# A change to a kernel

A Trainium2 kernel in raw Bass. Each change is traced through the code before it is run; then its result is given, and at the end why.

## The inputs

From the reference program:

~~~python
D_MODEL = 2048
BATCH = 1
SEQ = 256
DEPTH = 1
CHUNK = 64
EPS = 1e-6
S5_GROUPS = 32
S5_GROUP_DIM = 16
S5_WIDTH = S5_GROUPS * S5_GROUP_DIM
S5_STATE = 64
S5_DT_MIN = 1e-3
S5_DT_MAX = 1e-1
HG_HEADS = 6
HG_DK = 128
HG_DV = 128
HG_KEY_WIDTH = HG_HEADS * HG_DK
HG_WIDTH = HG_HEADS * HG_DV
ML_HEADS = 4
ML_DH = 192
ML_WIDTH = ML_HEADS * ML_DH
ML_CONV = 4
MIX_WIDTH = S5_WIDTH + HG_WIDTH + ML_WIDTH
N_BRANCH = 3
FFN_DIM = 5632
FFN_CONV = 3
IN_WIDTHS = (S5_WIDTH,
             HG_KEY_WIDTH, HG_KEY_WIDTH,
             HG_WIDTH, HG_WIDTH,
             ML_WIDTH, ML_WIDTH, ML_WIDTH,
             ML_HEADS, ML_HEADS,
             N_BRANCH * D_MODEL)
IN_TOTAL = 12040
_first_inputs = first_inputs
_narrow_inputs = first_inputs
MLA_HEADS = 8
Q_LORA = 512
KV_LORA = 512
QK_NOPE = 128
QK_ROPE = 64
V_DIM = 128
ROPE_THETA = 10000.0
Q_BLOCK = 128
DIL_HEADS = 8
DIL_DIM = 128
DIL_PATTERNS = ((128, 1), (512, 4), (2048, 16))
DIL_BLOCK = 64
N_BRANCH_2 = 2
def setup_inputs(seed=0):
    out = dict(first_inputs(seed))
    for name, value in second_inputs(seed + 1).items():
        if name != "x":
            out[name + "_2"] = value
    return out
def setup_inputs(seed=0):
    import zlib
    import numpy as np
    out = dict(_drawn_inputs(seed))
    spreads = {}
    factors = {'g_mix_2': 8.0,
     'b_gate_2': 8.0,
     'g_cq_2': 8.0,
     'w_uq_2': 8.0,
     'g_ckv_2': 8.0,
     'w_ukv_2': 6.286,
     'g_q_nope_2': 8.0,
     'g_q_rope_2': 8.0,
     'g_k_nope_2': 8.0,
     'g_k_rope_2': 8.0,
     'g_q_dil_2': 64.0,
     'g_k_dil_2': 64.0,
     'w_o_mla_2': 6.285,
     'g_ffn_2': 29.765}
    for name, (base, spread) in spreads.items():
        noise = np.random.default_rng([zlib.crc32(name.encode()), seed]).standard_normal(out[name].shape)
        drawn = base * np.exp(spread * noise) if base else spread * noise
        out[name] = __import__('jax').numpy.asarray(drawn.astype(out[name].dtype))
    for name, factor in factors.items():
        out[name] = (out[name] * factor).astype(out[name].dtype)
    return out
~~~

## The kernel

This version passes the check below. Parts that the changes do not touch are left out, as marked.

~~~python
from contextlib import ExitStack
import numpy as np
import concourse.bass as bass
from concourse import mybir
F32 = mybir.dt.float32
R32 = mybir.dt.float32r
I32 = mybir.dt.int32
ALU = mybir.AluOpType
ACT = mybir.ActivationFunctionType
AX = mybir.AxisListType
P = 128
T = 256
TB = T // P
D = 2048
KT = D // P
EPS = 1e-6
RING = 4
UNIT = KT * P
AHEAD = 2
S5_TILES = 4
S5_STATES = 16
S5_STEPS = 8
S5_SIDE = 16
S5_ROWS = 32
HG = 6
ML = 4
ML_DH = 192
ML_TILES = 6
FF = 5632
FF_TILES = FF // P
DOWN = FF_TILES // 4
W_SHIFT = 960
LATE = 12
SPLIT_UP = 34
HEADS = 8
SLOPES = [2.0 ** -(h + 1) for h in range(HEADS)]
MASKED = -1e30
TWO_PI = 2 * np.pi
PI_HI, PI_MID = 6.28125, 0.0019350051879882812
PI_LO = TWO_PI - PI_HI - PI_MID
ROUND = 1.5 * 2 ** 23
PI_IN = 3.1415925
VEC = [("mix_norm", 16), ("final_norm", 16), ("ffn_norm", 16), ("g_mix", 16), ("g_ffn", 16),
       ("b_gate", 32), ("ffn_conv", 4 * 88), ("ml_conv", 5 * 6), ("s5_d", 4), ("b_glu", 4), ("hg_lb", 6),
       ("hg_norm", 6), ("ml_norm", 6), ("g_cq", 4), ("g_ckv", 4), ("g_q_nope", 1), ("g_k_nope", 1),
       ("g_q_rope", 2), ("g_k_rope", 2), ("g_q_dil", 1), ("g_k_dil", 1), ("lam_re", 16), ("lam_im", 16),
       ("log_dt", 16), ("b_ig", 1), ("b_fg", 1)]
VAT, _n = {}, 0
for _name, _w in VEC:
    VAT[_name] = _n
    _n += _w
VCOLS = _n
U0, CX0, F0, O0, Q0, OG0 = 0, 4, 10, 16, 22, 28
M_TILES = 34
PIECES = []
for _h in range(ML):
    _j = 3 * (_h // 2)
    PIECES.append([(_j, 0, 128, 0), (_j + 1, 0, 64, 128)] if _h % 2 == 0
                  else [(_j + 1, 64, 128, 0), (_j + 2, 0, 128, 64)])
# ... lines 60 to 66 stand in the diff
    return (2, c - 2 * KT) if c >= 2 * KT else ((1 if c < 20 else 0), c - KT)
def gate_tile(c):
    for first, last, at in ((0, 20, 62), (20, 38, 28), (38, 46, 82), (46, 48, 90)):
        if first <= c < last:
            return at + c - first
GATE_TILE = {gate_of(c): gate_tile(c) for c in range(GATES)}
WHOLE2 = 3
SPLIT2 = IN2 + GATES2 + TOKENS2
class Count:
    def __init__(self, sem):
        self.sem, self.base, self.i, self.per, self.k = sem, 0, None, 0, 0
    def add(self, n=1):
        self.k += n
    def value(self):
        if self.i is None or self.per == 0:
            return self.base + self.k
        return self.i * self.per + (self.base + self.k)
    def enter(self, i, per):
        self.base, self.k, self.i, self.per = self.base + self.k, 0, i, per
    def leave(self, rounds):
        assert self.k == self.per, (self.k, self.per)
        self.base, self.k, self.i, self.per = self.base + self.per * rounds, 0, None, 0
class Units:
    def __init__(self, landed, rounded, lowered, consumed, drained):
        self.pos = 0
        self.landed, self.rounded, self.lowered, self.consumed, self.drained = (
            [Count(s) for s in sems] for sems in (landed, rounded, lowered, consumed, drained))
    def next(self, drained=True, split=False):
        s = self.pos % RING
        self.pos += 1
        self.landed[s].add(16)
        before, free = self.consumed[s].value(), self.drained[s].value()
        self.consumed[s].add()
        if split:
            self.rounded[s].add()
            self.lowered[s].add()
        if drained:
            self.drained[s].add()
        return s, self.landed[s].value(), before, self.consumed[s].value(), free
    def enter(self, i, turns=1, drained=1, split=0):
        self.turns = turns
        for counts, per in ((self.landed, 16), (self.rounded, split), (self.lowered, split),
                            (self.consumed, 1), (self.drained, drained)):
            for c in counts:
                c.enter(i, per * turns)
# ... lines 112 to 116 left out
        for _ in range(n):
# ... lines 118 to 131 left out
def build(nc, t, out):
    with ExitStack() as ctx:
# ... lines 134 to 142 left out
        vec = sb("vec", [P, VCOLS])
        cst = sb("cst", [P, 3, P])
        pick = sb("pick", [P, 3, 2 * HEADS - 1])
        w_if = sb("w_if", [P, KT, 32 + ML])
        ones = sb("ones", [P, P])
        acol = sb("acol", [P, TB, ML])
        lb = sb("lb", [P, 4, HG])
# ... lines 150 to 157 left out
        arena = sb("arena", [P, ARENA])
# ... lines 159 to 169 left out
        in2 = [part[:, k] for part, n in ((in2_early, 8), (in2_mid, 3), (in2_next, 1), (in2_late, KT - LATE))
# ... lines 171 to 175 left out
        u_high = alias("u_high", arena_base, [P, S5_TILES, T], 127)
# ... lines 177 to 183 left out
        ups = [part[:, k] for part in (up_early, up_late) for k in range(8)]
        acts_both = alias("acts_both", arena_base, [P, 2, FF_TILES, T], 0)
        acts_low, acts_high = acts_both[:, 0], acts_both[:, 1]
        MT = tiles(0, M_TILES)
        VN = arena[:, 34 * T:46 * T].rearrange("p (b h c) -> p b h c", b=TB, c=P)
        W = 94 * T
        CONV, CA, QH, KH = tiles(78 * T, 6), MT[:, CX0:CX0 + 6], tiles(W + 6 * T, 6), tiles(W + 12 * T, 6)
        rows = arena[0:ML, W + 18 * T:W + 24 * T].rearrange("p (k t) -> p k t", t=T)
        MB, TH = tiles(W + 24 * T, 4), tiles(W + 28 * T, 4)
        PM = arena[:, W:W + 6 * T].rearrange("p (h c) -> p h c", h=ML)
        HH, MSQ = CA, QH
        HK, HPR, HX1 = tiles(W, 6), tiles(W + 6 * T, 6), tiles(W + 12 * T, 6)
        HX0, HF, HQ = MT[:, CX0:CX0 + 6], MT[:, F0:F0 + 6], MT[:, Q0:Q0 + 6]
        PD = tiles(W + 18 * T, 6)
        PO = arena[:, W + 24 * T:W + 27 * T].rearrange("p (h c) -> p h c", h=HG)
# ... lines 199 to 205 left out
        c_re, c_im, c_new, c_tmp = (arena[:, a * T:(a + 2) * T].rearrange("p (n c) -> p n c", c=S5_ROWS)
# ... lines 207 to 244 left out
        hmask_landed, band_landed, x_stored = sem("hmask_landed"), sem("band_landed"), sem("x_stored")
        ones_set = sem("ones_set")
        dve_chain, act_chain = sem("dve_chain"), sem("act_chain")
        norm_squared, norm_summed = sem("norm_squared"), sem("norm_summed")
        norm_mean, norm_rooted, norm_done = sem("norm_mean"), sem("norm_rooted"), sem("norm_done")
        norm_rows, norm_spread = sem("norm_rows_ready"), sem("norm_rows_spread")
# ... lines 251 to 259 left out
        hg_x, hg_scored, hg_taken, hg_out, hg_kept = (sem("hg_x"), sem("hg_scored"), sem("hg_taken"),
# ... lines 261 to 264 left out
        s5_fed, s5_in, s5_states = sem("s5_fed"), sem("s5_input_turned"), sem("s5_states")
        s5_c_made = sem("s5_output_matrix_made")
        s5_pre, s5_gelu = sem("s5_pre"), sem("s5_gelu")
        s5_gate, s5_done = sem("s5_gate"), sem("s5_done")
        s5_b_landed, s5_c_landed, s5_out = sem("s5_b_landed"), sem("s5_c_landed"), sem("s5_out")
# ... lines 270 to 292 left out
        def v(name, n=0, rows_=P):
            c = VAT[name] + n
            return vec[0:rows_, c:c + 1]
        def all_tiles(sq, n):
            return [[(ones[:], sq[:, k]) for k in range(n)]]
        def picked(h, part=0):
            return pick[:, part, HEADS - 1 - h:2 * HEADS - 1 - h]
# ... lines 300 to 306 left out
        NORMS = [
            X_NORM,
            dict(src=HH, sq=MSQ, rows=ML, n=ML_DH, groups=[
                [(picked(h, 1 + a // 64 if b - a < P else 0), MSQ[:, k]) for k, a, b, _ in PIECES[h]]
                for h in range(ML)]),
            dict(src=HO, sq=HSQ, rows=HG, groups=each_tile(HSQ, HG), n=P),
# ... lines 313 to 332 left out
        def _(sp):
            units = Units(landed, rounded, lowered, consumed, drained)
            gains = VAT["mix_norm"] + KT
# ... lines 336 to 349 left out
            sp.dma_start(vec[:, 0:gains], t["vec"][:, 0:gains]).then_inc(gain_landed, 16)
# ... lines 351 to 355 left out
            sp.dma_start(vec[:, gains:], t["vec"][:, gains:]).then_inc(vec_landed, 16)
# ... lines 357 to 361 left out
            sp.dma_start(hmask, t["hmask"]).then_inc(hmask_landed, 16)
# ... lines 363 to 378 left out
            for part in range(2):
                for half in range(2):
                    c = slice(half * 4 * ML_DH, (half + 1) * 4 * ML_DH)
                    load_half(t["w_qk"][part][:, c], 4 * ML_DH, after=[part, part + 2])
# ... lines 383 to 388 left out
            sp.wait_ge(norm_done, 3)
            sp.dma_start(s5_c, t["s5_c"]).then_inc(s5_c_landed, 16)
# ... lines 391 to 436 left out
        def _(pe):
# ... lines 438 to 563 left out
            casts = [0]
            def spread_rows():
                rows_ = NORMS[norm[0] - 1]["rows"]
                casts[0] += 1
                pe.wait_ge(norm_rows, casts[0])
                for h in range(rows_):
                    last = mm(bank[4 + h // 2][:, h % 2], spread(h, P), xrs[:])
                last.then_inc(norm_spread, 1)
            def rows_back():
                pe.wait_ge(norm_done, norm[0])
            def banks_back():
                pe.wait_ge(norm_mean, norm[0])
            def turn_factor(factor):
                for b in range(TB):
                    c = slice(b * ML, (b + 1) * ML)
                    last = mm(bank[RING + 1][:, 1, c], factor[0:ML, b * P:(b + 1) * P], ident[0:ML, 0:ML])
# ... lines 580 to 620 left out
            pe.wait_ge(norm_done, 1)
# ... lines 622 to 627 left out
            for k in range(KT):
                last = mm(bank[7][0:32 + ML, 0], w_if[:, k], hT[:, k], k == 0, k == KT - 1)
# ... lines 630 to 651 left out
            for part in range(2):
                if part:
                    pe.wait_ge(qk_ready, 1)
                for h in range(ML):
                    if h % 2 == 0:
                        s = take_half()
                    for o, q0, q1, e in PIECES[h]:
                        for n, (k, _, _, _) in enumerate(PIECES[h]):
# ... lines 660 to 668 left out
            for b in range(TB):
                mm(bank[4][:, 0, b * ML:(b + 1) * ML], rows[:, 2, b * P:(b + 1) * P], ident[0:ML, 0:ML])
            for h in range(ML):
                last = mm(bank[5 + h // 2][:, h % 2], spread(h, ML), rows[:, 3])
# ... lines 673 to 676 left out
            for h in range(ML):
                last = mm(bank[5 + h // 2][:, h % 2], spread(h, ML), rows[:, 5])
# ... lines 679 to 681 left out
            for h in range(ML):
                for b in range(TB):
                    for n, (k, p0, p1, _) in enumerate(PIECES[h]):
                        last = mm(bank[4 + h][:, b, b * P:T], KH[p0:p1, k, b * P:(b + 1) * P],
                                  QH[p0:p1, k, b * P:T], n == 0, n == 1)
                last.then_inc(ml_scored, 1)
            gate()
            pe.wait_ge(ml_p, ML)
            for h in range(ML):
# ... lines 691 to 696 left out
            for h in range(ML):
                for k, p0, p1, e in PIECES[h]:
                    c = h * ML_DH + e
                    mm(bank[4 + k // 2][p0:p1, k % 2], vals[:, 0, c:c + p1 - p0], PM[:, h, 0:T], True, False)
                    last = mm(bank[4 + k // 2][p0:p1, k % 2, P:T], vals[:, 1, c:c + p1 - p0],
# ... lines 702 to 709 left out
            for lvl in range(9):
                pe.wait_ge(hg_x, lvl + 1)
                if lvl:
                    pe.wait_ge(hg_taken, lvl)
                X = [HX0, HX1][lvl % 2]
                for h in range(HG):
                    if lvl == 8:
                        last = mm(bank_row[4 + h // 4][:, h % 4 * P:(h % 4 + 1) * P], X[:, h, 0:P], X[:, h, P:T])
                    else:
                        for b in range(TB):
                            c = slice(b * P, (b + 1) * P)
                            last = mm(bank[4 + h // 2][:, h % 2, c], (X if lvl else HK)[:, h, c],
                                      (X if lvl else HQ)[:, h, c])
                last.then_inc(hg_scored, 1)
                if lvl < 8:
                    gate()
            pe.wait_ge(hg_taken, 9)
            for h in range(HG):
                mm(bank[4 + h // 2][:, h % 2, 0:P], VN[:, 0, h], PD[:, h, 0:P])
                mm(bank[4 + h // 2][:, h % 2, P:T], VN[:, 0, h], PO[:, h], True, False)
                last = mm(bank[4 + h // 2][:, h % 2, P:T], VN[:, 1, h], PD[:, h, P:T], False, True)
            last.then_inc(hg_out, 1)
            gate()
            sum_squares()
            gate()
            spread_rows()
            gate()
            rows_back()
            def s5_feed(f):
                if f:
                    pe.wait_ge(s5_in, f)
                for part in range(2):
                    c = (4 * (f // 2) + 2 * part + f % 2) * P
                    for n in range(4):
                        r = slice(S5_ROWS * n, S5_ROWS * (n + 1))
                        last = mm(bank[4 + n][:, part], s5_b[r, c:c + P], MT[r, U0 + f])
                last.then_inc(s5_fed, 1)
            def s5_output(f):
                pe.wait_ge(s5_states, f + 1)
                if f == 0:
                    pe.wait_ge(s5_c_made, 1)
                else:
                    pe.wait_ge(s5_pre, f)
                for n in range(4):
                    o = bank[0][S5_ROWS * n:S5_ROWS * (n + 1)]
                    mm(o[:, 0], c_new[:, 4 * f + n], SR[:, n])
                for n in range(4):
                    o = bank[0][S5_ROWS * n:S5_ROWS * (n + 1)]
                    mm(o[:, 1], c_new[:, 4 * f + n], tmp_r[:, n], True, False)
                    mm(o[:, 1], c_im[:, 4 * f + n], SI[:, n], False, False)
                    last = mm(o[:, 1], c_im[:, 4 * f + n], tmp_i[:, n], False, True)
                last.then_inc(s5_out, 1)
            pe.wait_ge(norm_done, 3)
            pe.wait_ge(s5_b_landed, 16)
# ... lines 764 to 773 stand in the diff
            pe.wait_ge(s5_gelu, 1)
            for f in range(S5_TILES):
                if f % 2 == 0:
                    s = take_half()
                for k in range(S5_TILES):
                    c = (f % 2 * S5_TILES + k) * P
                    last = mm(bank[4 + f // 2][:, f % 2], half_raw[:, s, c:c + P], GA[:, k], k == 0, k == 3)
                if f % 2:
                    last.then_inc(half_consumed[s], 1)
            y = [(u_high[:, k], y_low[:, U0 + k]) for k in range(4)]
            for m, at in enumerate((Q0, O0)):
                y += [(y_high[:, 6 * m + k], y_low[:, at + k]) for k in range(6)]
            def branches(first):
                def body(s):
# ... lines 788 to 794 stand in the diff
                return body
            unit_split(branches(True))
            for j in range(3):
                unit_split(branches(False))
            rounds_split(3, branches(False))
            merged_out(out_both)
            raw_unit(lambda waits: project_pairs(ups, waits))
            for j in range(3):
                unit_split(project_pairs(ups))
            rounds_split(21, project_pairs(ups))
            down(0)
            raw_unit(lambda waits: project_pairs(in2, waits), second=True)
            unit_split(project_pairs(in2))
            rounds_split(2, project_pairs(in2))
            banks_back()
            rows_back()
            turn_factor(in2_rs)
            rounds_split(4, project_pairs(in2))
            for g in range(GATES2):
                unit_split(project_pairs(in2))
                if g in (4, 10):
                    banks_back()
                if g in (17, 24):
                    rows_back()
                if g in (0, 4, 10, 17, 24):
                    sum_squares()
                if g in (14, 21):
                    spread_rows()
            tokens(True, in2_high, in2_low)
            tokens(False, in2_high, in2_low)
            def latent(src):
                def body(s, at):
                    for o in range(4):
                        for k in range(4):
                            c = (o * 4 + k) * P
                            last = mm(bank[at + o // 2][:, o % 2], ring[:, s, c:c + P], src[:, k], k == 0, k == 3)
                    return last
                return body
            def latent_tokens(s, at):
                for b in range(TB):
                    for k in range(4):
                        last = mm(bank_row[at + b], CKV[:, k, b * P:(b + 1) * P],
                                  ring[:, s, k * 512:(k + 1) * 512], k == 0, k == 3)
                return last
            latent_slots = []
            def latent_unit(j, body):
# ... lines 841 to 847 left out
            pe.wait_ge(norm_done, N_CKV + 1)
# ... lines 849 to 856 left out
            def scores(i):
# ... lines 858 to 860 left out
                if h == HEADS:
                    pe.wait_ge(norm_done, N_KD + 1)
                if h == 0:
                    pe.wait_ge(norm_done, N_KN + 1)
# ... lines 865 to 906 left out
            for i in range(2 * HEADS):
# ... lines 908 to 920 left out
                if i == 0:
                    pe.wait_ge(norm_done, N_KN + 1)
# ... lines 923 to 944 left out
        def _(act):
# ... lines 946 to 949 left out
            def link(ins):
                ins.then_inc(act_chain, 1)
                chain.add()
                act.wait_ge(act_chain, chain.value())
# ... lines 954 to 980 left out
            def tokens(dst, g, split, factor=None, first=False):
# ... lines 982 to 988 left out
                for b in range(TB):
                    A(dst[:, b, 4 * g:4 * g + 4].rearrange("p h c -> p (h c)"), bank_row[banks[b]],
                      ACT.Copy, scale=1.0 if factor is None else factor[:, b, 0:1]).then_inc(drained[banks[b]], 1)
# ... lines 992 to 1045 left out
            def square():
                n = NORMS[norm[0]]
                norm[0] += 1
                act.wait_ge(norm_done, norm[0] - 1)
# ... lines 1050 to 1077 left out
            for j in range(10):
# ... lines 1079 to 1081 left out
                if j == 1:
                    act.wait_ge(vec_landed, 16)
                    c = VAT["log_dt"]
                    A(s5c[:, 0], vec[:, c:c + S5_STATES], ACT.Exp).then_inc(s5_fn, 1)
                if j == 8:
# ... lines 1087 to 1089 left out
                    A(lb[:, 1], lb[:, 0], ACT.Exp).then_inc(lb_exp, 1)
# ... lines 1091 to 1094 left out
            link(A(acol[:], bank[RING + 1][:, 1, 0:TB * ML].rearrange("p (b h) -> p b h", h=ML), ACT.Copy))
            for g in range(3):
                tokens(VN, g, True, acol)
            def apply(n, function):
                s, _, _, _, free = units.next()
                act.wait_ge(drained[s], free + 1)
                A(MT[:, n], MT[:, n], function).then_inc(mix_done, 1)
# ... lines 1102 to 1152 left out
            A(acol[:], bank[4][:, 0, 0:TB * ML].rearrange("p (b h) -> p b h", h=ML), ACT.Copy)
# ... lines 1154 to 1162 left out
            for h in range(ML):
# ... lines 1164 to 1190 left out
            for c in range(19, GATES_FED):
                round_gate()
                gate(c)
            act.wait_ge(s5_out, S5_TILES)
            act.wait_ge(norm_done, 3)
            for m, at in enumerate((Q0, O0)):
                A(y_high[:, 6 * m:6 * m + 6], MT[:, at:at + 6], ACT.Copy).then_inc(y_rounded, 1)
            round_gate()
            gate(GATES_FED)
            act.wait_ge(s5_pre, S5_TILES)
            A(GA, GA, ACT.Gelu_apprx_tanh).then_inc(s5_gelu, 1)
            for c in range(GATES_FED + 1, GATES - 1):
# ... lines 1203 to 1209 left out
            for f in range(S5_TILES):
                last = A(MT[:, U0 + f], bank[4 + f // 2][:, f % 2], ACT.Sigmoid, bias=v("b_glu", f))
            last.then_inc(s5_gate, 1)
            round_weights(UNIT)
            act.wait_ge(s5_done, 1)
            A(u_high[:], MT[:, U0:U0 + S5_TILES], ACT.Copy).then_inc(y_rounded, 1)
# ... lines 1216 to 1226 left out
            def pair_round(i, cols, late, first=False):
                for j in range(2):
                    round_weights(cols[2 * j])
                    if first and j == 0:
                        root()
                        act.wait_ge(norm_done, norm[0])
# ... lines 1233 to 1276 left out
            for u in range(IN2 + GATES2):
# ... lines 1278 to 1280 left out
                if u == 14:
                    act.wait_ge(factor_turned, 2)
                    link(A(acol[:], bank[RING + 1][:, 1, 0:TB * ML].rearrange("p (b h) -> p b h", h=ML), ACT.Copy))
# ... lines 1284 to 1294 left out
                if g == 8:
                    act.wait_ge(norm_done, N_CKV + 1)
# ... lines 1297 to 1336 left out
            act.wait_ge(norm_done, N_QR + 1)
# ... lines 1338 to 1385 left out
        def _(dve):
# ... lines 1387 to 1390 left out
            M, ADD, SUB, MAX, MIN = ALU.mult, ALU.add, ALU.subtract, ALU.max, ALU.min
            def link(ins):
                ins.then_inc(dve_chain, 1)
                chain.add()
                dve.wait_ge(dve_chain, chain.value())
            def stt(o, a, s, b, op0=M, op1=M, **kw):
                return V.scalar_tensor_tensor(out=o, in0=a, scalar=s, in1=b, op0=op0, op1=op1, **kw)
            def tt(o, a, b, op=M):
                return V.tensor_tensor(o, a, b, op)
            ahead = Units(landed, rounded, lowered, consumed, drained)
            def lower_weights(cols):
                s, _, _, _, _ = ahead.next(False, split=True)
                dve.wait_ge(rounded[s], ahead.rounded[s].value())
                tt(w_low[:, s, 0:cols], ring[:, s, 0:cols], w_high[:, s, 0:cols].bitcast(F32), SUB)\
# ... lines 1405 to 1427 left out
            casts = [0]
            def row_factors():
                n = NORMS[norm[0]]
                norm[0] += 1
                casts[0] += 1
                dve.wait_ge(norm_summed, norm[0])
                ms, rs, tmp = xms[0:n["rows"]], xrs[0:n["rows"]], xtmp[0:n["rows"]]
                V.tensor_scalar(ms, bank[4][0:n["rows"], 0], 1.0 / n["n"], EPS, M, ADD).then_inc(norm_mean, 1)
                dve.wait_ge(norm_rooted, norm[0])
                link(V.reciprocal(rs, rs))
                link(tt(tmp, ms, rs))
                link(tt(tmp, tmp, rs))
                link(V.tensor_scalar(tmp, tmp, -0.5, 1.5, M, ADD))
                tt(rs, rs, tmp).then_inc(norm_rows, 1)
            def factor(h):
                return bank[4 + h // 2][:, h % 2]
# ... lines 1444 to 1451 left out
            for k in range(KT):
                dve.wait_ge(start_rounded, k + 1)
                stt(mix_low[:, k], xT[:, k], v("mix_norm", k), mix_high[:, k].bitcast(F32), M, SUB)\
# ... lines 1455 to 1470 left out
            V.tensor_copy(xtmp[:, 0:1], xrs[:, 0:1]).then_inc(norm_done, 1)
            c = VAT["lam_re"]
            lr, li = vec[:, c:c + S5_STATES], vec[:, c + S5_STATES:c + 2 * S5_STATES]
            dt_, e_, th, kk, r1, kc, r2, mag, sn, cs, den, cr, ci, nci, t1, am1 = (s5c[:, j] for j in range(16))
            zr, zi = s5c[:, 2], s5c[:, 3]
            def reduced(o, k, shift):
                link(V.tensor_scalar(k, th, 1.0 / TWO_PI, shift / TWO_PI, M, ADD))
                link(V.tensor_scalar(k, k, ROUND, None, ADD))
                link(V.tensor_scalar(k, k, ROUND, None, SUB))
                link(stt(o, k, -PI_HI, th, M, ADD))
                link(stt(o, k, -PI_MID, o, M, ADD))
                link(stt(o, k, -PI_LO, o, M, ADD))
                link(V.tensor_scalar(o, o, shift, PI_IN, ADD, MIN))
                return V.tensor_scalar(o, o, -PI_IN, None, MAX)
            def unit_modulus(re, im):
                link(tt(den, re, re))
                link(tt(t1, im, im))
                link(tt(den, den, t1, ADD))
                link(V.tensor_scalar(den, den, -0.5, 1.5, M, ADD))
                link(tt(re, re, den))
                link(tt(im, im, den))
# ... lines 1492 to 1496 left out
            def s5_angles_shifted():
                reduced(r2, kc, float(np.pi / 2)).then_inc(s5_arg, 1)
                c = VAT["hg_lb"]
                tt(lb[:, 0], vec[:, c:c + HG], vec[:, c:c + HG], SUB).then_inc(lb_arg, 1)
            def hg_bounds():
                dve.wait_ge(lb_exp, 1)
                link(V.reciprocal(lb[:, 2], lb[:, 1]))
                link(tt(lb[:, 2], lb[:, 2], lb[:, 1]))
                link(tt(lb[:, 0], lb[:, 2], lb[:, 2], SUB))
                link(V.tensor_scalar(lb[:, 1], lb[:, 0], -1.0, 1.0, M, ADD))
# ... lines 1507 to 1513 left out
            def s5_power(k):
# ... lines 1515 to 1517 left out
                link(tt(b[:, 0], b[:, 0], t1, SUB))
                link(stt(b[:, 1], a[:, 0], 2.0, a[:, 1]))
                unit_modulus(b[:, 0], b[:, 1])
            def s5_table(j, k):
# ... lines 1522 to 1526 left out
                re, im = powers[:, 2 * j, :, 0:d], powers[:, 2 * j + 1, :, 0:d]
# ... lines 1528 to 1530 left out
                link(tt(to_re, re, cw))
                link(tt(tmp[:, :, 0:d], im, sw))
                link(tt(to_re, to_re, tmp[:, :, 0:d], SUB))
                link(tt(to_im, re, sw))
                link(tt(tmp[:, :, 0:d], im, cw))
                link(tt(to_im, to_im, tmp[:, :, 0:d], ADD))
            def s5_input_factors():
# ... lines 1538 to 1548 left out
                link(tt(ci, ci, t1, SUB))
                link(tt(ci, ci, den))
                link(V.tensor_scalar(nci, ci, -1.0, None, M))
            def ml_conv(k):
                x, o = MT[:, CX0 + k], CONV[:, k]
                w = [v("ml_conv", 5 * k + j) for j in range(5)]
                link(V.tensor_scalar(o, x, w[3], w[4], M, ADD))
                for j in range(1, 4):
                    last = stt(o[:, j:], x[:, 0:T - j], w[3 - j], o[:, j:], M, ADD)
# ... lines 1558 to 1560 left out
            def empty(u):
# ... lines 1562 to 1564 left out
                tt(MT[:, n], bank[s + RING if u < RING else s][:, 0], xrs[:]).then_inc(drained[s], 1)
            MIX = 46
            for u in range(MIX):
# ... lines 1568 to 1591 left out
                if u >= MIX - KT:
                    k = u - (MIX - KT)
                    stt(hT[:, k], xT[:, k], v("mix_norm", k), xrs[:]).then_inc(h_normed, 1)
# ... lines 1595 to 1598 left out
            def lower_gate():
                for half in range(2):
                    s, _, _, _, _ = half_units.next(False, split=True)
                    dve.wait_ge(half_rounded[s], half_units.rounded[s].value())
                    tt(half_low[:, s], half_raw[:, s], half_high[:, s].bitcast(F32), SUB).then_inc(half_lowered[s], 1)
            dve.wait_ge(if_summed, 1)
            link(V.tensor_scalar(rows[:, 2], bank[7][0:ML, 0], v("b_ig", 0, ML), None, ADD))
            link(V.tensor_scalar(rows[:, 3], bank[7][32:32 + ML, 0], v("b_fg", 0, ML), None, ADD))
            stt(rows[:, 0], rows[:, 3], -1.0, rows[:, 3], M, MAX).then_inc(rows_abs, 1)
            link(V.tensor_scalar(rows[:, 3], rows[:, 3], 0.0, None, MIN))
            for q in range(RING):
                k = slice(4 * q, 4 * q + 4)
                dve.wait_ge(h_rounded, q + 1)
                tt(h_low[:, k], hT[:, k], h_high[:, k].bitcast(F32), SUB).then_inc(h_lowered, 1)
            dve.wait_ge(rows_log, 1)
            link(tt(rows[:, 3], rows[:, 3], rows[:, 0], SUB))
            link(V.memset(rows[:, 4], 1.0))
            link(V.tensor_tensor_scan(rows[:, 1], rows[:, 4], rows[:, 3], 0.0, M, ADD))
            link(tt(rows[:, 2], rows[:, 2], rows[:, 1], SUB))
            link(V.tensor_tensor_scan(rows[:, 3], rows[:, 2], rows[:, 2], 0.0, MAX, MAX))
            tt(rows[:, 4], rows[:, 1], rows[:, 3], ADD).then_inc(rows_ready, 1)
            lower_gate()
            lower_gate()
            dve.wait_ge(qk_ready, 2)
            dve.wait_ge(cast_taken, 1)
            for h in range(ML):
                V.tensor_scalar(PM[:, h, 0:T], MB[:, h], acol[:, 0, h:h + 1], 0.0, SUB, MAX)
                V.tensor_scalar(PM[:, h, T:], MB[:, h, P:], acol[:, 1, h:h + 1], 0.0, SUB, MAX).then_inc(ml_arg, 1)
            lower_gate()
            def s5_turn(f, part):
                four = slice(4 * f, 4 * f + 4)
                size = [P, 4, S5_SIDE, S5_SIDE]
                lo_c, lo_s = (powers[:, j, four].rearrange("p n (o a) -> p n o a", o=1).broadcast_to(size)
                              for j in (0, 1))
                hi_c, hi_s = (powers[:, j, four].rearrange("p n (a o) -> p n a o", o=1).broadcast_to(size)
                              for j in (2, 3))
                c4, s4, t4 = (x.rearrange("p n (a b) -> p n a b", b=S5_SIDE) for x in (*turns[f], tiles((4 if f else 74) * T, 4)))
                if part == 0:
                    link(tt(c4, hi_c, lo_c))
                    link(tt(t4, hi_s, lo_s))
                    link(tt(c4, c4, t4, SUB))
                else:
                    link(tt(s4, hi_c, lo_s))
                    link(tt(t4, hi_s, lo_c))
                    link(tt(s4, s4, t4, ADD))
            s5_turn(0, 0)
            s5_turn(0, 1)
            lower_gate()
            dve.wait_ge(cst_landed, 48)
            for h in range(ML):
                dve.wait_ge(ml_exp, h + 1)
                dve.wait_ge(ml_scored, h + 1)
                link(tt(PM[:, h, 0:T], PM[:, h, 0:T], bank[4 + h][:, 0]))
                link(tt(PM[:, h, T:], PM[:, h, T:], bank[4 + h][:, 1, P:]))
                for at in (0, T):
                    last = tt(PM[:, h, at:at + P], PM[:, h, at:at + P], causal)
                last.then_inc(ml_p, 1)
            lower_gate()
            dve.wait_ge(cast_taken, 2)
            dve.wait_ge(ml_den, 1)
            for j in range(2):
                th = TH[:, 2 * j:2 * j + 2]
                link(stt(th, bank[4 + j][:], -1.0, th, M, MAX))
                last = tt(th, bank[4 + j][:], th, MAX)
                if j == 0:
                    link(last)
            last.then_inc(ml_den_taken, 1)
            dve.wait_ge(ml_den_taken, 1)
            lower_gate()
            V.reciprocal(TH, TH).then_inc(ml_rden, 1)
            dve.wait_ge(ml_rden, 1)
            dve.wait_ge(ml_num, 1)
            for h in range(ML):
                for k, p0, p1, _ in PIECES[h]:
# ... lines 1673 to 1697 stand in the diff
                B = 1 << (lvl - 1)
                X = [HX0, HX1][lvl % 2]
                if lvl >= 3:
                    dve.wait_ge(hg_scored, lvl - 1)
                x, q, k, pf, pr = (halves(a, B) for a in (X, HQ, HK, HF, HPR))
                tt(x[:, :, 1], q[:, :, 1], pf[:, :, 1])
                tt(x[:, :, 0], k[:, :, 0], pr[:, :, 0]).then_inc(hg_x, 1)
                if B < P:
# ... lines 1706 to 1713 stand in the diff
                    V.tensor_copy(PO[:, 0:4].rearrange("p h c -> p (h c)"), bank_row[4])
                    V.tensor_copy(PO[:, 4:6].rearrange("p h c -> p (h c)"), bank_row[5][:, 0:2 * P]).then_inc(hg_taken, 1)
                else:
                    m = hmask[:, lvl:lvl + 1].broadcast_to([P, 4, P])
                    for j in range(3):
# ... lines 1719 to 1728 stand in the diff
            dve.wait_ge(norm_spread, casts[0])
            for h in range(HG):
                last = stt(HO[:, h], HO[:, h], v("hg_norm", h), factor(h))
            link(last)
# ... lines 1733 to 1747 stand in the diff
                tt(GA[:, f], GA[:, f], bank[0][:, 1], SUB).then_inc(s5_pre, 1)
            for f in range(S5_TILES):
                turn_c, turn_s = turns[f]
                if f:
                    s5_turn(f, 0)
# ... lines 1753 to 1759 stand in the diff
                tt(tmp_i, turn_s, late[:, :, 1])
                tt(SI, turn_c, late[:, :, 1]).then_inc(s5_in, 1)
                dve.wait_ge(s5_in, f + 1)
                lower_gate()
# ... lines 1764 to 1770 stand in the diff
                    V.tensor_tensor_scan(tmp_r[:, n], m, SR[:, n], 0.0, M, ADD)
                    last = V.tensor_tensor_scan(tmp_i[:, n], m, SI[:, n], 0.0, M, ADD)
                link(last)
                lower_gate()
                link(tt(SR, turn_c, tmp_r))
# ... lines 1776 to 1788 stand in the diff
                    .then_inc(y_lowered, 1)
            for c in range(GATES):
                units.drained[2 * c % RING + 1].add()
            lower_weights(UNIT)
            dve.wait_ge(s5_gate, 1)
            tt(MT[:, U0:U0 + 4], MT[:, U0:U0 + 4], GA).then_inc(s5_done, 1)
            lower_weights(UNIT)
            dve.wait_ge(y_rounded, 3)
            tt(y_low[:, U0:U0 + S5_TILES], MT[:, U0:U0 + S5_TILES], u_high[:].bitcast(F32), SUB).then_inc(y_lowered, 1)
            merges = [0]
            def merge(pair, third, high, low, split):
                base = merges[0]
                merges[0] += 1
                if not split:
                    ahead.skip(units.pos + KT - ahead.pos, False)
                def lower_merged(n):
                    dve.wait_ge(merged_rounded, KT * base + n + 1)
                    tt(low[:, n], out_sum[:, n], high[:, n].bitcast(F32), SUB).then_inc(merged_lowered, 1)
                for n in range(KT):
                    s, _, _, there, free = units.next()
                    if split or n >= KT - AHEAD:
                        lower_weights(UNIT)
                    if n > 1:
                        lower_merged(n - 2)
                    if n == KT - 1:
                        lower_merged(n - 1)
                    dve.wait_ge(consumed[s], there)
                    two = pair(n)
                    gated = tt(two, two, bank[s][:])
                    if third:
                        gated.then_inc(dve_chain, 1)
                        chain.add()
                        gated = tt(third(n), third(n), bank[RING + s][:, 0])
                    link(gated)
                    last = tt(out_sum[:, n], two[:, 0], two[:, 1], ADD)
                    if third:
                        link(last)
                        last = tt(out_sum[:, n], out_sum[:, n], third(n), ADD)
                    last.then_inc(drained[s], 1)
                    if n == KT - 1:
                        dve.wait_ge(drained[s], free + 1)
                lower_merged(KT - 1)
            raws = [0]
            def lower_raw(n, high, low, gain):
                dve.wait_ge(raw_rounded, KT * raws[0] + n + 1)
                stt(low, xT[:, n], gain, high.bitcast(F32), M, SUB).then_inc(raw_lowered, 1)
# ... lines 1835 to 1861 left out
            def raw_root():
                rs = reciprocal_root()
                V.tensor_copy(xtmp[:, 0:1], rs[:, 0:1]).then_inc(norm_done, 1)
                dve.wait_ge(norm_done, norm[0])
# ... lines 1866 to 1918 left out
            c2, c3 = VAT["final_norm"], VAT["g_mix"]
            tt(s5c[:, 0], vec[:, c2:c2 + KT], vec[:, c3:c3 + KT]).then_inc(gains_made, 1)
# ... lines 1921 to 1923 left out
            def convolved(n, half, o, s):
                def w(c):
                    return vec[:, bass.ds(n * 4 + (VAT["ffn_conv"] + c), 1)]
# ... lines 1927 to 1933 left out
                link(stt(o[:, 1:], x[:, 0:T - 1], w(1), o[:, 1:], M, ADD))
                last = stt(o[:, 2:], x[:, 0:T - 2], w(0), o[:, 2:], M, ADD)
# ... lines 1936 to 1962 left out
            def feed_forward(made, links):
# ... lines 1964 to 1980 left out
                for part in (slice(SPLIT_UP, FF_TILES - 2), slice(FF_TILES - 2, FF_TILES)):
                    acts.add()
                    dve.wait_ge(acts_rounded, acts.value())
                    tt(acts_low[:, part], ACTS[:, part], acts_high[:, part].bitcast(F32), SUB)\
# ... lines 1985 to 2000 left out
            V.tensor_copy(xtmp[:, 0:1], final_rs[:, 0:1]).then_inc(norm_done, 1)
# ... lines 2002 to 2004 left out
            link(stt(xms[:], bank[5][:, 0], 1.0 / D, xms[:], M, M))
# ... lines 2006 to 2013 left out
            V.tensor_copy(xtmp[:, 0:1], in2_rs[:, 0:1]).then_inc(norm_done, 1)
# ... lines 2015 to 2018 left out
            dve.wait_ge(norm_done, norm[0])
# ... lines 2020 to 2031 left out
            def root_step():
# ... lines 2033 to 2042 left out
                casts[0] += 1
                tt(rs, rs, tmp).then_inc(norm_rows, 1)
                dve.wait_ge(norm_rows, casts[0])
            def latent_step(src, gain):
                root = root_step()
                for k in range(4):
                    last = stt(src[:, k], src[:, k], v(gain, k), root[:, 0])
                last.then_inc(norm_done, 1)
                dve.wait_ge(norm_done, norm[0])
            def heads_step(x, gain):
                dve.wait_ge(norm_spread, casts[0])
                for j in range(HEADS // 2):
                    last = stt(x[:, 2 * j:2 * j + 2], x[:, 2 * j:2 * j + 2], v(gain), bank[4 + j][:])
                last.then_inc(norm_done, 1)
                dve.wait_ge(norm_done, norm[0])
            def key_step():
                root = root_step()
                for half in range(2):
                    last = stt(KR[:, half], KR[:, half], v("g_k_rope", half), root[:, 0])
                last.then_inc(norm_done, 1)
                dve.wait_ge(norm_done, norm[0])
# ... lines 2064 to 2071 left out
            for u in range(WHOLE2, IN2):
# ... lines 2073 to 2077 left out
                if 6 <= u < 6 + KT:
                    k = u - 6
                    link(stt(xT[:, k], xT[:, k], v("final_norm", k), final_rs))
# ... lines 2081 to 2104 left out
            def rope(x1, x2, n):
# ... lines 2106 to 2110 left out
                link(tt(x1, a, b, SUB))
# ... lines 2112 to 2118 left out
            for half in range(2):
                for g in range(2):
                    k = 2 * half + g
                    last = stt(QR[:, k], QR[:, k], v("g_q_rope", half), root[:, g])
            link(last)
            rope(QR[:, 0:2], QR[:, 2:4], 2).then_inc(norm_done, 1)
# ... lines 2125 to 2129 left out
            def lower_output(i):
# ... lines 2131 to 2135 left out
                tt(low, y, high.bitcast(F32), SUB).then_inc(y2_lowered, 1)
            def prepare(i):
# ... lines 2138 to 2146 left out
                link(stt(e, s[:], P ** -0.5, BS[h % 2], M, ADD))
                link(V.tensor_reduce(m[:, 0:2], e, axis=AX.X, op=MAX))
                V.tensor_scalar(m[:, 2:4], m[:, 0:2], -1.0, None, M).then_inc(at_max, 1)
            def share(i):
                h, e, m = HEAD_ORDER[i], ES[i % 2], small[:, i % 2]
                dve.wait_ge(at_exp, i + 1)
                if h >= HEADS:
                    for b in range(TB):
                        last = stt(e[:, b], e[:, b], 1.0, band[:, 2 + b], M, M, accum_out=m[:, 4 + b:5 + b])
# ... lines 2156 to 2224 left out
def host_layout(g):
# ... lines 2226 to 2234 left out
    qk = np.zeros((2, P, ML, 2, ML_DH), np.float32)
    for h in range(ML):
        for n, (_, lo, hi, e) in enumerate(PIECES[h]):
            for part in range(2):
                qk[part, lo:hi, h, n] = g["ml_w_qk"][0][h, e:e + hi - lo, part * ML_DH:(part + 1) * ML_DH]
    a["w_qk"] = qk.reshape(2, P, 8 * ML_DH)
    s5b = np.zeros((P, 2, S5_TILES, P), np.float32)
    s5c = np.zeros((P, 2, S5_STATES, S5_ROWS), np.float32)
    for part in range(2):
        b = g[("s5_b_re", "s5_b_im")[part]][0]
        c = g[("s5_c_re", "s5_c_im")[part]][0]
        for q in range(32):
            f, s = 16 * (q % 8), 64 * (q % 2)
            s5b[f:f + 16, part, q // 8, s:s + 64] = b[q].T
            s5c[s:s + 64, part, q // 2, f % S5_ROWS:f % S5_ROWS + 16] = c[q].T
# ... lines 2250 to 2272 left out
    vec = np.zeros((P, VCOLS), np.float32)
    def put(name, cols, rows=P):
        vec[0:rows, VAT[name]:VAT[name] + cols.shape[1]] = cols
# ... lines 2276 to 2289 left out
    put("ml_norm", columns(g["ml_norm"][0]))
# ... lines 2291 to 2299 left out
    put("b_ig", g["ml_b_ig"][0].reshape(ML, 1), ML)
    put("b_fg", g["ml_b_fg"][0].reshape(ML, 1), ML)
    a["vec"] = vec
# ... lines 2303 to 2316 left out
    for lvl in range(1, 8):
        B = 1 << (lvl - 1)
        s, q = i[:, None], i[None]
        hm[:, lvl] = (s // (2 * B) == q // (2 * B)) & (s // B % 2 == 0) & (q // B % 2 == 1)
# ... lines 2321 to 2334 left out
~~~

## The check

Each version is built for the chip and then run in the instruction-level simulator with its race detector on. The run must end, and the outputs must be finite and agree with the reference within bounds. A version can fail by a data race, a semaphore race, a deadlock, NaN or inf, wrong values, a read of memory that it has not written, or a refusal by the build. The simulator fills memory that was never written with NaN and refuses most reads of bytes that still belong to an earlier tile.

## Change 1, to the kernel above

~~~diff
--- before.py
+++ after.py
@@ -60,7 +60,7 @@
 HEAD_ORDER = [8, 9, 10, 0, 11, 1, 12, 2, 13, 3, 14, 4, 15, 5, 6, 7]
 IN2, GATES2, TOKENS2 = 26, 32, 8
 GATES, HALF = 48, UNIT // 2
-GATES_FED = 44
+GATES_FED = 42
 def gate_of(c):
     if c < KT:
         return (0 if c < 4 else 1), c
@@ -764,10 +764,10 @@
             s5_feed(0)
             for c in range(19, GATES_FED):
                 gate()
-                if c in (21, 26, 33):
-                    s5_feed({21: 1, 26: 2, 33: 3}[c])
-                if c in (24, 31, 38):
-                    s5_output({24: 0, 31: 1, 38: 2}[c])
+                if c in (21, 26, 32):
+                    s5_feed({21: 1, 26: 2, 32: 3}[c])
+                if c in (23, 29, 35):
+                    s5_output({23: 0, 29: 1, 35: 2}[c])
             s5_output(3)
             for c in range(GATES_FED, GATES):
                 gate()
@@ -788,7 +788,6 @@
                     for o, lo, hi in ((bank[s][:, 1], 4, 10), (bank[RING + s][:, 0], 10, 16), (bank[s][:, 0], 0, 4)):
                         if first:
                             pe.wait_ge(y_lowered, 3 if lo == 0 else 2)
-                            pe.wait_ge(s5_gate, 1)
                         for k in range(lo, hi):
                             last = mm3(o, s, k, *y[k], k == lo, k == hi - 1)
                     return last
@@ -1673,25 +1672,6 @@
                     last = tt(HH[p0:p1, k], bank[4 + k // 2][p0:p1, k % 2], TH[p0:p1, h])
             last.then_inc(ml_h, 1)
             lower_gate()
-            for h in range(HG):
-                last = (V.tensor_scalar(HF[:, h], HF[:, h], lb[:, 1, h:h + 1], lb[:, 0, h:h + 1], M, ADD))
-            link(last)
-            V.tensor_scalar(HK, HF, -1.0, 1.0, M, ADD).then_inc(hg_x, 1)
-            V.memset(PD, 0.0)
-            row_factors()
-            lower_gate()
-            dve.wait_ge(norm_spread, casts[0])
-            for h in range(ML):
-                for k, p0, p1, _ in PIECES[h]:
-                    c = VAT["ml_norm"] + k
-                    last = stt(HH[p0:p1, k], HH[p0:p1, k], vec[p0:p1, c:c + 1], factor(h)[p0:p1])
-            link(last)
-            tt(MT[:, O0:O0 + 6], HH, MT[:, O0:O0 + 6]).then_inc(norm_done, 1)
-            dve.wait_ge(norm_done, 2)
-            lower_gate()
-            link(V.memset(HPR, 1.0))
-            dve.wait_ge(hg_x, 1)
-            dve.wait_ge(hmask_landed, 16)
             def halves(ap, B):
                 return ap.rearrange("p k t -> p (k t)").rearrange("p (n two b) -> p n two b", two=2, b=B)
             def meet(lvl):
@@ -1706,8 +1686,25 @@
                     n = [P, HG * T // (2 * B), B]
                     link(tt(pr[:, :, 0], pr[:, :, 0], pf[:, :, 1, B - 1:B].broadcast_to(n)))
                     link(tt(pf[:, :, 1], pf[:, :, 1], pf[:, :, 0, B - 1:B].broadcast_to(n)))
+            for h in range(HG):
+                last = (V.tensor_scalar(HF[:, h], HF[:, h], lb[:, 1, h:h + 1], lb[:, 0, h:h + 1], M, ADD))
+            link(last)
+            V.tensor_scalar(HK, HF, -1.0, 1.0, M, ADD).then_inc(hg_x, 1)
+            V.memset(PD, 0.0)
+            link(V.memset(HPR, 1.0))
+            dve.wait_ge(hg_x, 1)
             meet(1)
-            meet(2)
+            row_factors()
+            lower_gate()
+            dve.wait_ge(norm_spread, casts[0])
+            for h in range(ML):
+                for k, p0, p1, _ in PIECES[h]:
+                    c = VAT["ml_norm"] + k
+                    last = stt(HH[p0:p1, k], HH[p0:p1, k], vec[p0:p1, c:c + 1], factor(h)[p0:p1])
+            link(last)
+            tt(MT[:, O0:O0 + 6], HH, MT[:, O0:O0 + 6]).then_inc(norm_done, 1)
+            dve.wait_ge(norm_done, 2)
+            dve.wait_ge(hmask_landed, 16)
             for lvl in range(9):
                 dve.wait_ge(hg_scored, lvl + 1)
                 if lvl == 8:
@@ -1719,10 +1716,11 @@
                         last = V.copy_predicated(PD[:, 2 * j:2 * j + 2].rearrange("p k (b c) -> p (k b) c", c=P), m,
                                                  bank_row[4 + j].rearrange("p (k c) -> p k c", c=P))
                     last.then_inc(hg_taken, 1)
-                if 1 <= lvl <= 6:
+                if lvl <= 6:
                     meet(lvl + 2)
                 if lvl < 8:
                     lower_gate()
+            lower_gate()
             lower_gate()
             row_factors()
             lower_gate()
@@ -1733,15 +1731,17 @@
             tt(HQ, HO, MT[:, OG0:OG0 + 6]).then_inc(norm_done, 1)
             dve.wait_ge(norm_done, 3)
             lower_gate()
-            def s5_output_matrix():
+            def s5_output_matrix(part):
                 re, im = (x.rearrange("p (n o) -> p n o", o=1).broadcast_to([P, S5_STATES, S5_ROWS]) for x in (cr, ci))
-                dve.wait_ge(s5_c_landed, 16)
-                link(tt(c_new, c_re, re))
-                link(tt(c_tmp, c_im, im))
-                link(tt(c_new, c_new, c_tmp, SUB))
-                link(tt(c_tmp, c_re, im))
-                link(tt(c_im, c_im, re))
-                tt(c_im, c_im, c_tmp, ADD).then_inc(s5_c_made, 1)
+                if part == 0:
+                    dve.wait_ge(s5_c_landed, 16)
+                    link(tt(c_new, c_re, re))
+                    link(tt(c_tmp, c_im, im))
+                    link(tt(c_new, c_new, c_tmp, SUB))
+                else:
+                    link(tt(c_tmp, c_re, im))
+                    link(tt(c_im, c_im, re))
+                    tt(c_im, c_im, c_tmp, ADD).then_inc(s5_c_made, 1)
             def s5_kept(f):
                 dve.wait_ge(s5_out, f + 1)
                 link(stt(GA[:, f], MT[:, U0 + f], v("s5_d", f), bank[0][:, 0], M, ADD))
@@ -1753,7 +1753,6 @@
                     lower_gate()
                     s5_turn(f, 1)
                     lower_gate()
-                    s5_kept(f - 1)
                 dve.wait_ge(s5_fed, f + 1)
                 tt(tmp_r, turn_s, late[:, :, 0])
                 tt(SR, turn_c, late[:, :, 0])
@@ -1764,7 +1763,9 @@
                 link(tt(SR, SR, tmp_i, ADD))
                 link(tt(SI, SI, tmp_r, SUB))
                 if f == 0:
-                    s5_output_matrix()
+                    s5_output_matrix(0)
+                else:
+                    s5_kept(f - 1)
                 lower_gate()
                 for n in range(4):
                     m = mag[:, 4 * f + n:4 * f + n + 1].broadcast_to([P, T])
@@ -1776,13 +1777,14 @@
                 link(tt(SI, turn_s, tmp_r))
                 link(tt(tmp_r, turn_s, tmp_i))
                 tt(tmp_i, turn_c, tmp_i).then_inc(s5_states, 1)
+                dve.wait_ge(s5_states, f + 1)
+                if f == 0:
+                    s5_output_matrix(1)
                 lower_gate()
-                dve.wait_ge(s5_states, f + 1)
-                if f > 1:
-                    lower_gate()
-            s5_kept(S5_TILES - 1)
             for c in range(GATES_FED, GATES):
                 lower_gate()
+                if c == GATES_FED + 1:
+                    s5_kept(S5_TILES - 1)
             for m, at in enumerate((Q0, O0)):
                 dve.wait_ge(y_rounded, m + 1)
                 tt(y_low[:, at:at + 6], MT[:, at:at + 6], y_high[:, 6 * m:6 * m + 6].bitcast(F32), SUB)\
~~~

### Trace

1. The diff in order.
- `GATES_FED` 44→42: the split point of the gate loops on three engines.
- PE: `s5_feed(3)` moves from gate 33 to 32, and `s5_output` 0/1/2 from gates 24/31/38 to 23/29/35.
- PE: `pe.wait_ge(s5_gate, 1)` leaves `branches(True)`, which writes `bank[s]` and `bank[RING + s]`.
- DVE: the HF/HK/PD block, `V.memset(HPR, 1.0)` and `meet(1)` now stand before `row_factors()`. `meet(2)` enters the level loop. One `lower_gate()` moves from before `meet(1)` to after the loop. The `hmask_landed` wait moves down to just before the loop.
- DVE: `s5_output_matrix` is split in two (`c_new`, `c_im`, `c_tmp`, `s5_c_made`).
- DVE: `s5_kept` moves (`bank[0]`, `GA`, `s5_pre`), and the extra `lower_gate()` for f > 1 goes.

2. Gate totals on DVE, numbering the calls L0 up. L0 and L1 follow `rows_ready`, L2 `ml_arg`, L3 `s5_turn`, L4 `ml_p`, L5 `ml_den_taken`, L6 `ml_h`, L7 `row_factors()`. The level loop gives L8..L15. L16 and L17 follow it, L18 follows the second `row_factors()`, and L19 follows `norm_done` 3. State tile f=0 gives L20..L23, f=1 L24..L29, f=2 L30..L35, f=3 L36..L41. `range(42, 48)` gives L42..L47. That is 48 calls = `GATES`. The old split was 24 + 4 and the new one is 22 + 6, both 28. The counts agree.

3. Does the S5 schedule on PE lock against DVE? PE gate c needs L(c).
- `s5_feed(1)` follows gate 21 and waits for `s5_in` 1, which comes before L20. DVE then waits for `s5_fed` 2 after L25, which PE reaches at gate 21.
- `s5_output(0)` follows gate 23. `s5_states` 1 and `s5_c_made` 1 both come before L23, because `s5_output_matrix(1)` stands before that call.
- `s5_kept(0)` sits between L26 and L27 and needs `s5_out` 1, which PE reaches after gate 23.
- Middle trip: `s5_feed(2)` after gate 26 has `s5_in` 2 from before L26. `s5_output(1)` after gate 29 has `s5_states` 2 before L29 and `s5_pre` 1 before L27. `s5_kept(1)`, between L32 and L33, then finds `s5_out` 2.
- Last trip: `s5_feed(3)` after gate 32 has `s5_in` 3 before L32. `s5_output(2)` after gate 35 has `s5_pre` 2. `s5_kept(2)` lies after L38. `s5_output(3)` follows gate 41, with `s5_states` 4 before L41 and `s5_pre` 3 before L39.
- `s5_kept(3)` follows L43 and needs `s5_out` 4, which needs only L41.
No cycle appears between PE and DVE.

4. ACT waits for `s5_out` 4 after its loop to 41, then does one `round_gate()`, `gate(42)` and the wait on `s5_pre` 4. That needs L43, so gate 43 must be rounded by then. The printed tail ends its loop at `GATES - 1`, which fits rounding one gate ahead: the `round_gate()` beside `gate(GATES_FED)` would then be gate 43's. The opening rounds are left out, so this is consistent but not proved. No deadlock is shown.

5. Level loop: does `meet` read or write too early? `meet(lvl + 2)` at lvl=0 is `meet(2)`, which writes HX0. HX0 is `MT[:, CX0:CX0 + 6]`, the same as `CA`, which is HH. The last HH read is `tt(MT[:, O0:O0 + 6], HH, ...)`, followed by `dve.wait_ge(norm_done, 2)` before the loop. HH is closed. `meet(1)` uses `[HX0, HX1][1]` = HX1 at W+12T, the old KH, whose readers finished before `ml_num`. At lvl=6, `meet(8)` waits for `hg_scored` 7, already met. PE at lvl 1 waits for `hg_x` 2 and `hg_taken` 1, neither of which depends on its own gate 9. `hmask_landed` still precedes the first masked copy. These close.

6. What else is at the moved HPR? The views are `HK, HPR, HX1 = tiles(W, 6), tiles(W + 6 * T, 6), tiles(W + 12 * T, 6)` and `CONV, CA, QH, KH = ..., tiles(W + 6 * T, 6), ...`, with `HH, MSQ = CA, QH`. So HPR and MSQ are the same 6·T columns of the arena.

`NORMS[1]` has `src=HH, sq=MSQ`, and its groups take `MSQ[:, k]` as matmul operands. The squares of HH, which exist only after `last.then_inc(ml_h, 1)`, therefore go into these bytes. PE's row sums read them, and `norm_summed` reports the sums.

The question is whether anything holds `V.memset(HPR, 1.0)` until those sums are done. In the old order `row_factors()` came first, with its `dve.wait_ge(norm_summed, norm[0])`, so the memset was behind the sums. In the new order, after `ml_h`, DVE runs one `lower_gate()` (L6), the HF and HK instructions with a `link`, the PD memset, then the HPR memset. `row_factors()`, and so the wait on `norm_summed` 2, stands after `meet(1)`.

7. Could the waits in between give that order by another way?
- `link` waits on `dve_chain`, raised by DVE itself.
- `hg_x` 1 is DVE's own increment and is waited on after the memset.
- L6 waits on `half_rounded`, raised by ACT when it rounds gate 6's halves. That says something about ACT, not about PE having read MSQ. The printed HG sequence puts `sum_squares()` between two gates; the ML equivalent is left out, but rounding gate 6 is needed before PE can run gate 6, and no printed line makes it wait for the second norm's sums.
The Trainium skill's overview page says the engines run in parallel and synchronise only through semaphores, and that unsynchronised access to one memory is a real hazard. So the DVE memset to W+6T..W+12T is unordered with ACT's square writes and PE's square reads. `meet(1)` also touches HPR (`pr[:, :, 0]` is read, then multiplied by `pf`) before the norm's wait. The suspicion stands: two engines use the same SBUF bytes with nothing ordering them.

8. Removed `s5_gate` wait. For lo=0 PE waits for `y_lowered` 3, which follows `s5_done`, itself after DVE's `dve.wait_ge(s5_gate, 1)`. For lo=4 and lo=10 it waits only for `y_lowered` 2. The lo=10 sum goes to `bank[RING + s][:, 0]`; banks 4 and 5 are those the sigmoids read. If s is 0 or 1, the PSUM page's bank collision applies unless the first unit's rounding stands behind the sigmoids on ACT. One `round_weights(UNIT)` is printed after them, and lines 1203 to 1209 may hold an earlier one. This stays undecided and is later than step 6.

9. `s5_output_matrix` halves: part 0 ends with a linked subtraction into `c_new`; part 1 links `c_tmp` and `c_im` and increments `s5_c_made` on its last write. `c_re` is not overwritten in part 0. The span of `c_tmp` depends on left-out lines, so whether other work uses it between the halves is not settled here. The operands are unchanged in kind, so legality is not at issue.

10. Weighing. Counts and the PE/DVE schedule hold. The certain fault is the missing order between the HPR memset and the MSQ square and sum, met around the matrix-memory norm, well before the S5 tail. The PSUM question of step 8 is only possible and of the same class. If the writes really interleaved, the row sums would also be spoiled, but a race detector would be expected to report the unordered accesses first. The forecast is a data race on MSQ/HPR.

Verdict before the run: it fails with a data race (chance of passing: 5 in 100).

### Result

The version failed with a data race.

~~~text
RaceCondition: Single-core race (core 0)
WRITE(arena) without proper synchronization with prior op READ(arena) which is PE instruction #2313, but this WRITE is only synchronized with PE instructions through #2264.
Prior Instruction I-2364 :  PE Matmult wait:S[norm_squared]>=1 out=[dt.float32@late_set:[[2048, 8], [1, 256]]] in=[dt.float32@arena_set+25600:[[33744, 128], [1, 256]], dt.float32@pick_set+7:[[45, 128], [1, 8]]] start_tensor_calc=True stop_tensor_calc=False tile_size=(128, 32) tile_position=(0, 0) 
Current Instruction I-12254 : DVE Memset out=[dt.float32@arena_set+25600:[[33744, 128], [1, 1536]]] mode=Const constant=1065353216  update:S[dve_chain]++1
~~~

## Trying a fix

Step 6: the Memset of 1536 floats at 25600 is HPR; PE #2313 reads MSQ there, and DVE has seen PE only through #2264. Supply `norm_summed` first. Likewise `s5_kept(f - 1)` now follows tile f's writes over `SR`, `SI`, `tmp_r`, `tmp_i`; its `s5_out` wait must precede them.

~~~diff
--- before.py
+++ after.py
@@ -1692,4 +1692,5 @@
             V.tensor_scalar(HK, HF, -1.0, 1.0, M, ADD).then_inc(hg_x, 1)
             V.memset(PD, 0.0)
+            dve.wait_ge(norm_summed, norm[0] + 1)
             link(V.memset(HPR, 1.0))
             dve.wait_ge(hg_x, 1)
@@ -1754,4 +1755,6 @@
                     s5_turn(f, 1)
                     lower_gate()
+                if f:
+                    dve.wait_ge(s5_out, f)
                 dve.wait_ge(s5_fed, f + 1)
                 tt(tmp_r, turn_s, late[:, :, 0])
~~~

The first wait is the one `row_factors()` makes next, with the same value, after the same L6, so it adds no cycle. The second needs outputs after gates 23, 29 and 35, whose `s5_states`, `s5_c_made` and `s5_pre` are raised earlier. No count changes. What remains is step 8's PSUM question, likely harmless if 46 whole units make s equal 2, and the left-out span of `c_tmp`. A pass is likelier than not. Chance of passing: 80 in 100.

The patched version passed the check.

The run confirms that `dve.wait_ge(norm_summed, norm[0] + 1)` closes the reported race, a cure; the patched version was not run on a chip. The `HPR` memset and `meet(1)` give up their overlap with the row sums, but still precede `row_factors()`. The `s5_out` wait was never tested alone, so its need is not proven, and the try's use of 46 units to settle step 8 rests on left-out lines: `MIX = 46` is printed, but not every call that takes a slot.

## Why change 1 failed

The deciding rule is the message's, and the overview page of the Trainium skill agrees: engines run in parallel, and unsynchronised access to one memory is a real hazard. Before the change `row_factors()`, with its wait on the row sums, stood ahead of the memset.

The same rule bears on the S5 tiles: what PE reads for one tile may be overwritten for the next only behind `s5_out`, a wait that `s5_kept(f - 1)` made before the change.

On a chip the ones could replace squares before they are summed and spoil the norm; not run.

The trace in hindsight. Step 6 decided it with the shared columns, and step 7 excluded `dve_chain`, `hg_x` and the gate lowering as substitutes, partly over left-out lines.

Step 3 checked the moved `s5_kept` for deadlock only. `s5_fed` 2 comes after gate 21 and `s5_output(0)` after gate 23, so `s5_fed` does not replace the wait on `s5_out`. L25 would replace it only if ACT could not round gate 25 before PE had passed that output, which rests on left-out lines. A second race is likely, but no run shows it.

Step 4 and the doubts of steps 8 and 9 rest on left-out lines too. The patched version still lacks the `s5_gate` wait and keeps the split matrix, so neither fails in the simulator.

To carry over. When a memset or other first write is moved ahead of a step that contains a semaphore wait, compute the addresses of every alias of its region and check that the waits before the write, directly or through other engines, still order it after the last reads and writes of those bytes on other engines. When a helper that begins with a wait is moved later, check which writes that wait used to hold back.
